# A change to a kernel

A Trainium2 kernel in raw Bass. Each change is traced through the code before it is run; then its result is given, and at the end why.

## The inputs

From the reference program:

~~~python
D_MODEL = 1024
BATCH = 1
SEQ = 1024
DEPTH = 1
DEC_BATCH = 8
DEC_SEQ = 4
PAST_LEN = 1024
PAGE_SIZE = 128
A_HEADS = 8
A_HEAD_DIM = 64
A_ROT_DIM = A_HEAD_DIM // 4
A_PATTERNS = ((128, 1), (512, 4), (2048, 16))
A_MAX_WINDOW = 2048
A_WIDTH = A_HEADS * A_HEAD_DIM
B_HEADS = 8
B_NOPE_DIM = 64
B_ROPE_DIM = 32
B_V_DIM = 64
B_Q_LORA = 384
B_KV_LORA = 256
D_FF = 4 * D_MODEL
PLE_DIM = 256
ROPE_THETA = 500000.0
RMS_EPS = 1e-6
Q_BLOCK = 128
IN_SPLITS = (A_WIDTH, A_WIDTH, A_WIDTH, B_Q_LORA, B_KV_LORA, B_ROPE_DIM, D_MODEL, D_MODEL)
D_IN = sum(IN_SPLITS)
kernel_name = 'hybrid_dilated_mla_decoder_step'
_drawn_inputs = setup_inputs
def setup_inputs(seed: int = 0) -> dict:
    key = jax.random.key(seed)
    ks = jax.random.split(key, 26)
    n_pages = PAST_LEN // PAGE_SIZE
    n_used = DEC_BATCH * n_pages
    n_phys = (5 * n_used + 3) // 4
    wb = min(A_MAX_WINDOW, PAST_LEN)
    f32 = jnp.float32
    def nrm(k, shape, scale=1.0):
        return jax.random.normal(k, shape, f32) * scale
    def gain(k, shape):
        return 1.0 + 0.05 * jax.random.normal(k, shape, f32)
    page_table = jax.random.permutation(ks[6], n_phys)[:n_used].reshape(DEC_BATCH, n_pages).astype(jnp.int32)
    return {
        'x_prompt': nrm(ks[0], (BATCH, SEQ, D_MODEL)),
        'x_sample': nrm(ks[1], (DEC_BATCH, DEC_SEQ, D_MODEL)),
        'cache_win_k': nrm(ks[2], (DEPTH, DEC_BATCH, wb, A_HEADS, A_HEAD_DIM)),
        'cache_win_v': nrm(ks[3], (DEPTH, DEC_BATCH, wb, A_HEADS, A_HEAD_DIM)),
        'cache_ckv': nrm(ks[4], (DEPTH, n_phys, PAGE_SIZE, B_KV_LORA)),
        'cache_kpe': nrm(ks[5], (DEPTH, n_phys, PAGE_SIZE, B_ROPE_DIM)),
        'page_table': page_table,
        'p_prompt': nrm(ks[7], (DEPTH, BATCH, SEQ, PLE_DIM)),
        'p_sample': nrm(ks[8], (DEPTH, DEC_BATCH, DEC_SEQ, PLE_DIM)),
        'g_mix': gain(ks[9], (DEPTH, D_MODEL)),
        'w_in': nrm(ks[10], (DEPTH, D_MODEL, D_IN), D_MODEL ** -0.5),
        'g_q': gain(ks[11], (DEPTH, B_Q_LORA)),
        'w_uq': nrm(ks[12], (DEPTH, B_Q_LORA, B_HEADS * (B_NOPE_DIM + B_ROPE_DIM)), B_Q_LORA ** -0.5),
        'g_kv': gain(ks[13], (DEPTH, B_KV_LORA)),
        'w_uk': nrm(ks[14], (DEPTH, B_KV_LORA, B_HEADS, B_NOPE_DIM), B_KV_LORA ** -0.5),
        'w_uv': nrm(ks[15], (DEPTH, B_KV_LORA, B_HEADS, B_V_DIM), B_KV_LORA ** -0.5),
        'w_oa': nrm(ks[16], (DEPTH, A_WIDTH, D_MODEL), A_WIDTH ** -0.5),
        'w_ob': nrm(ks[17], (DEPTH, B_HEADS * B_V_DIM, D_MODEL), (B_HEADS * B_V_DIM) ** -0.5),
        'w_o': nrm(ks[18], (DEPTH, D_MODEL, D_MODEL), D_MODEL ** -0.5),
        'g_ffn': gain(ks[19], (DEPTH, D_MODEL)),
        'w_up': nrm(ks[20], (DEPTH, D_MODEL, D_FF), D_MODEL ** -0.5),
        'w_down': nrm(ks[21], (DEPTH, D_FF, D_MODEL), D_FF ** -0.5),
        'g_ple': gain(ks[22], (DEPTH, D_MODEL)),
        'w_ple_gate': nrm(ks[23], (DEPTH, D_MODEL, D_MODEL), D_MODEL ** -0.5),
        'w_ple': nrm(ks[24], (DEPTH, PLE_DIM, D_MODEL), PLE_DIM ** -0.5),
        'g_final': gain(ks[25], (D_MODEL,)),
    }
def setup_inputs(seed=0):
    import zlib
    import numpy as np
    out = dict(_drawn_inputs(seed))
    spreads = {}
    factors = {'cache_kpe': 3.624, 'g_q': 8.0, 'g_ple': 22.136}
    for name, (base, spread) in spreads.items():
        noise = np.random.default_rng([zlib.crc32(name.encode()), seed]).standard_normal(out[name].shape)
        drawn = base * np.exp(spread * noise) if base else spread * noise
        out[name] = __import__('jax').numpy.asarray(drawn.astype(out[name].dtype))
    for name, factor in factors.items():
        out[name] = (out[name] * factor).astype(out[name].dtype)
    return out
~~~

## The kernel

This version passes the check below. Parts that the changes do not touch are left out, as marked.

~~~python
from contextlib import ExitStack
from types import SimpleNamespace
import numpy as np
import concourse.bass as bass
from concourse import mybir
F32 = mybir.dt.float32
F32R = mybir.dt.float32r
I32 = mybir.dt.int32
ALU = mybir.AluOpType
ACT = mybir.ActivationFunctionType
AX_X = mybir.AxisListType.X
P = 128
D = 1024
SEQ = 1024
NSEQ, TDEC = 8, 4
NS = NSEQ * TDEC
T = SEQ + NS
NT = SEQ // P + 1
ROWS = [P] * (NT - 1) + [NS]
CH = 352
NCH = T // CH
KD = D // P
# ... lines 23 to 33 left out
EPS = 1e-6
# ... lines 35 to 40 left out
BYTES = 4
# ... lines 42 to 46 left out
RW = RX + KD * T * BYTES
RM = RW + 6 * KD * P * BYTES
TOP = 229368
R_CQ = (TOP - NT * (QL + KL + RD) * BYTES) // 32 * 32 - 64
class Room:
    def __init__(self, nc, start, end=TOP):
        self.nc, self.next, self.end = nc, start, end
    def __call__(self, name, shape, dt=F32):
        size = -(-int(np.prod(shape[1:])) * BYTES // 32) * 32
        assert self.next + size <= self.end, (name, self.next + size, self.end)
        made = self.nc.alloc_sbuf_tensor_at(name, list(shape), dt, offset=self.next)
        self.next += size
        return made
def build(nc, io):
    with ExitStack() as ctx:
        g = SimpleNamespace(nc=nc, **io)
        g.stage_sems = []
        def sem(name):
            g.stage_sems.append(nc.alloc_semaphore(name=name))
            return g.stage_sems[-1]
        g.sem = sem
        g.bank = ctx.enter_context(nc.psum_tensor("bank", [P, 8, 512], F32))
# ... lines 69 to 74 left out
        room = Room(nc, BASE, MAIN)
        g.ident = room("ident", [P, P])
        g.ones = room("ones", [P, P])
        g.nhalf = room("nhalf", [P, 1])
        g.gains = room("gains", [P, 4, KD])
        g.rstd_bc = room("rstd_bc", [P, T])
# ... lines 81 to 85 left out
        room = Room(nc, R1, R2)
        g.h_hi = room("h_hi", [P, KD, T], F32R)
        g.h_lo = room("h_lo", [P, KD, T], F32R)
        room = Room(nc, R_CQ)
# ... lines 90 to 94 left out
        room = Room(nc, R1, R2)
        g.o_hi = room("o_hi", [P, KD, T], F32R)
        g.o_lo = room("o_lo", [P, KD, T], F32R)
        room = Room(nc, R2)
# ... lines 99 to 121 left out
def load_tokens(g):
    nc = g.nc
    room = Room(nc, R2, R_CQ)
# ... lines 125 to 128 left out
    stat = room("stat", [P, NT])
    diag = room("diag", [P, 2, P])
    gain_nat = room("gain_nat", [4 * KD, P])
    consts, x_squared, tr, t_copied, hg_ready, hi_done, lo_done, stat_ready, \
        rstd_ready, diag_ready, bc_full, stored, gain_in, gain_t, set_up, got_gain = map(
            g.sem, ("consts", "x_squared", "tr", "t_copied", "hg_ready", "hi_done",
                    "lo_done", "stat_ready", "rstd_ready", "diag_ready", "bc_full", "stored",
                    "gain_in", "gain_t", "set_up", "got_gain"))
    x_in = [g.sem(f"x_in{j}") for j in range(3)]
    with nc.Block() as block:
        @block.sync
        def _(sp):
            sp.dma_start(g.ident[:, :], g.ident_c).then_inc(consts, 16)
# ... lines 142 to 144 left out
            for t in range(NT):
# ... lines 146 to 149 left out
                sp.dma_start(x_nat[:ROWS[t], t % 3, :], src).then_inc(x_in[t % 3], 16)
# ... lines 151 to 154 left out
        def _(pe):
            pe.wait_ge(consts, 16)
            pe.wait_ge(gain_in, 64)
            pe.transpose(g.bank[:, 7, 0:4 * KD], gain_nat[:, :], g.ident[:4 * KD, :4 * KD]).then_inc(gain_t, 1)
# ... lines 159 to 169 left out
            for t in range(NT):
                pe.wait_ge(diag_ready, t + 1)
                pe.matmul(g.bank[:, 4 + t // 3, (t % 3) * P:(t % 3) * P + ROWS[t]], g.ones[:ROWS[t], :],
                          diag[:ROWS[t], t % 2, :ROWS[t]], start=True, stop=True).then_inc(bc_full, 1)
        @block.vector
        def _(dve):
            dve.memset(g.ones[:, :], 1.0)
            dve.memset(g.nhalf[:, :], -0.5)
            dve.memset(stat[:, :], float(D)).then_inc(set_up, 1)
# ... lines 179 to 181 left out
            for t in range(NT):
                for half in range(2):
# ... lines 184 to 192 left out
                    dve.tensor_tensor(hg[:, n % 2, :, :r], got, gain, ALU.mult).then_inc(hg_ready, 1)
            dve.wait_ge(rstd_ready, 1)
            dve.tensor_scalar(g.rstd8[:, :], g.rstd[:, :], E ** -0.5, None, ALU.mult)
            for t in range(NT):
                if t >= 2:
                    dve.wait_ge(bc_full, t - 1)
                dve.tensor_scalar(diag[:, t % 2, :], g.ident[:, :], g.rstd[:, t:t + 1], None, ALU.mult).then_inc(diag_ready, 1)
            for t in range(NT):
                dve.wait_ge(bc_full, min(NT, 3 * (t // 3) + 3))
                dve.tensor_copy(g.rstd_bc[:, t * P:t * P + ROWS[t]],
                                g.bank[:, 4 + t // 3, (t % 3) * P:(t % 3) * P + ROWS[t]])
        @block.scalar
        def _(act):
            act.wait_ge(set_up, 1)
            for t in range(NT):
# ... lines 208 to 210 left out
                act.activation(square[:ROWS[t], :], x_nat[:ROWS[t], t % 3, :], ACT.Square,
                               accum_out=stat[:ROWS[t], t:t + 1]).then_inc(x_squared, 1)
                for half in range(2):
                    n = 2 * t + half
                    act.wait_ge(hg_ready, n + 1)
                    act.activation(g.h_hi[:, 4 * half:4 * half + 4, t * P:t * P + ROWS[t]], hg[:, n % 2, :, :ROWS[t]],
                                   ACT.Copy).then_inc(hi_done, 1)
        @block.gpsimd
        def _(pool):
            for n in range(2 * NT):
                t, half = divmod(n, 2)
                pool.wait_ge(hi_done, n + 1)
                where = (slice(None), slice(4 * half, 4 * half + 4), slice(t * P, t * P + ROWS[t]))
                pool.tensor_tensor(g.h_lo[where], hg[:, n % 2, :, :ROWS[t]], g.h_hi[where].bitcast(F32),
                                   ALU.subtract).then_inc(lo_done, 1)
            pool.wait_ge(x_squared, NT)
            inverse_root(pool, g, g.rstd[:, :], stat[:, :], 1.0 / D, stat_ready, 1, rstd_ready)
def inverse_root(pool, g, out, total, scale, scaled, at, done):
    pool.tensor_scalar(out, total, scale, EPS, ALU.mult, ALU.add).then_inc(scaled, 1)
    pool.wait_ge(scaled, at)
    half = g.nhalf[:out.shape[0], :].to_broadcast(list(out.shape))
    pool.tensor_tensor(out, out, half, ALU.pow).then_inc(done, 1)
def project_natural(g):
    nc = g.nc
    room = Room(nc, R2, R_CQ)
    w_st = room("wn_st", [P, KD, 512])
    w_hi = room("wn_hi", [P, 2, KD, 512], F32R)
# ... lines 238 to 243 left out
    wn_in, wn_hi, wn_lo, n_full, n_got, roped, tabs, copies, ra_s = map(
        g.sem, ("wn_in", "wn_hi", "wn_lo", "n_full", "n_got", "roped", "tabs", "copies", "ra_s"))
    nat_out = [g.sem(f"nat_out{j}") for j in range(3)]
# ... lines 247 to 251 left out
    with nc.Block() as block:
# ... lines 253 to 266 left out
        def _(pool):
            for b, (c0, n) in enumerate(BLK_COLS):
                pool.wait_ge(wn_in, 16 * (b + 1))
                if b >= 2:
                    pool.wait_ge(n_full, NT * (b - 1))
                pool.tensor_copy(w_hi[:, b % 2, :, :n], w_st[:, :, :n]).then_inc(wn_hi, 1)
                pool.wait_ge(wn_hi, b + 1)
                pool.tensor_tensor(w_lo[:, b % 2, :, :n], w_st[:, :, :n], w_hi[:, b % 2, :, :n].bitcast(F32),
                                   ALU.subtract).then_inc(wn_lo, 1)
        @block.tensor
        def _(pe):
            for s, (b, t) in enumerate(steps):
# ... lines 279 to 283 left out
                toks = slice(t * P, t * P + ROWS[t])
                out = g.bank[:ROWS[t], s % 4, :n]
                for k in range(KD):
                    a, c = g.h_hi[:, k, toks], g.h_lo[:, k, toks]
                    w, v = w_hi[:, b % 2, k, :n], w_lo[:, b % 2, k, :n]
# ... lines 289 to 293 left out
        def _(act):
            for s, (b, t) in enumerate(steps):
                r, n = ROWS[t], BLK_COLS[b][1]
# ... lines 297 to 324 left out
        def _(dve):
            dve.wait_ge(tabs, 32)
            for m, (b, t) in enumerate(stored):
                if b == 4:
                    break
                r = ROWS[t]
                dve.wait_ge(n_got, 2 * NT + m + 1)
                rotate(dve, nat[:r, m % 3, :].rearrange("p (h e) -> p h e", e=E), 8,
                       cos_a[:r, t, :], sin_a[:r, t, :], ra[:r], rb[:r], H, ra_s, 2 * m, roped, m)
def rotate(dve, x, half, cos, sin, ra, rb, heads, step, at, done, turn):
    shape = [x.shape[0], heads, half]
    c, s = cos.unsqueeze(1).to_broadcast(shape), sin.unsqueeze(1).to_broadcast(shape)
    x1, x2 = x[:, :, 0:half], x[:, :, half:2 * half]
    if turn:
        dve.wait_ge(done, turn)
    dve.tensor_tensor(ra[:, 0], x1, c, ALU.mult)
    dve.tensor_tensor(ra[:, 1], x2, c, ALU.mult)
    dve.tensor_tensor(rb[:, 0], x2, s, ALU.mult)
    dve.tensor_tensor(rb[:, 1], x1, s, ALU.mult).then_inc(step, 1)
    dve.wait_ge(step, at + 1)
    dve.tensor_tensor(x1, ra[:, 0], rb[:, 0], ALU.subtract).then_inc(step, 1)
    dve.wait_ge(step, at + 2)
    dve.tensor_tensor(x2, ra[:, 1], rb[:, 1], ALU.add).then_inc(done, 1)
def load_unit(sp, g, j, turn, src, stage_free=None):
    if stage_free is not None:
        sp.wait_ge(g.w_split, stage_free)
    sp.dma_start(g.w_stage[:, j], src).then_inc((g.w_in0, g.w_in1)[j], 16)
def split_unit(pool, g, j, u, turn, chunk_done=None):
# ... lines 353 to 360 stand in the diff
    out = g.bank[:, bank, :CH]
    cols = slice(c * CH, (c + 1) * CH)
    for n, (kw, ka) in enumerate(ks):
        w, v = g.wu_hi[:, j, kw], g.wu_lo[:, j, kw]
        a, b = act_hi[:, ka, cols], act_lo[:, ka, cols]
        pe.matmul(out, w, a, start=n == 0, stop=False)
        pe.matmul(out, w, b, start=False, stop=False)
        last = pe.matmul(out, v, a, start=False, stop=n == len(ks) - 1)
    last.then_inc(g.full, 1)
def unit_room(g, room, tag):
    g.w_stage = room(f"w_stage_{tag}", [P, 2, KD, P])
    g.wu_hi = room(f"wu_hi_{tag}", [P, 2, KD, P], F32R)
    g.wu_lo = room(f"wu_lo_{tag}", [P, 2, KD, P], F32R)
def columns(w, m):
    return w.rearrange("(k p) c -> p k c", p=P)[:, :, bass.ds(m * P, P)]
def in_pairs(eng, n, body):
    body(0)
# ... lines 378 to 381 left out
def project_gates(g):
    nc = g.nc
    room = Room(nc, R2, R_CQ)
    unit_room(g, room, "gates")
    scaled = room("gt_scaled", [P, 2, CH])
    gate = room("gate_out", [P, 2, T])
    n = 2 * KD
    U, C = g.units, g.chunks
    scaled_ready, gate_ready = g.sem("gt_scaled_s"), g.sem("gt_ready")
    gate_out = [g.sem(f"gt_out{j}") for j in range(2)]
    gates = g.w_in[0].rearrange("(k p) c -> p k c", p=P)
    dst = g.gate_d.rearrange("a k p t -> (a k) p t")
    with nc.Block() as block:
        @block.sync
        def _(sp):
            def pair(i):
                for j in range(2):
                    load_unit(sp, g, j, None, gates[:, :, bass.ds(i * 256 + GATE_COL + j * P, P)],
                              None if first(i) else U + i * 2 + j - 1)
            in_pairs(sp, n, pair)
        @block.gpsimd
        def _(pool):
            def pair(i):
                for j in range(2):
                    split_unit(pool, g, j, i * 2 + U + j, i + g.turns, None if first(i) else i * 6 + C + 3 * j - 3)
            in_pairs(pool, n, pair)
        @block.tensor
        def _(pe):
            def pair(i):
                for j in range(2):
                    pe.wait_ge(g.w_split, i * 2 + U + j + 1)
                    for c in range(NCH):
                        if not first(i):
                            pe.wait_ge(g.free, i * 6 + C + 3 * j + c - 5)
                        multiply_chunk(pe, g, 3 * j + c, j, c, [(k, k) for k in range(KD)], g.h_hi, g.h_lo)
            in_pairs(pe, n, pair)
        @block.vector
        def _(dve):
            def pair(i):
                for q in range(6):
                    c = q % 3
                    dve.wait_ge(g.full, i * 6 + C + q + 1)
                    if not (first(i) and q < 2):
                        dve.wait_ge(gate_ready, i * 6 + q - 1)
                    dve.tensor_tensor(scaled[:, q % 2, :], g.bank[:, q, :CH], g.rstd_bc[:, c * CH:(c + 1) * CH],
                                      ALU.mult).then_inc(g.free, 1)
            in_pairs(dve, n, pair)
        @block.scalar
        def _(act):
            def pair(i):
                for q in range(6):
# ... lines 433 to 436 left out
                    act.activation(gate[:, j, c * CH:(c + 1) * CH], scaled[:, q % 2, :], ACT.Sigmoid).then_inc(gate_ready, 1)
                    if c == NCH - 1:
# ... lines 439 to 446 left out
def project_latents(g):
    nc = g.nc
    room = Room(nc, R1, R2)
    w_uq = room("w_uq_sb", [P, 3, H * BH])
    w_uk = room("w_uk_sb", [P, 2, H * E])
    cq_t = room("cq_t", [P, 3, T])
# ... lines 453 to 460 left out
    stat = room("lat_stat", [P, 2, NT])
    root = room("lat_root", [P, 2, NT])
    root_q = room("lat_root_q", [P, NT])
    w_ukt = room("w_ukt", [E, H, 2, P])
    (l_in, l_set, squared, scaled, rooted, rq_done, normed, turned, l_step, out_s, cq_full, cq_got,
     ck_full, ck_got, uk_full, uk_got, qf, qg, qr, qt, qtg, kf, kg, vf, vg, lf) = map(g.sem, (
# ... lines 467 to 469 left out
    with nc.Block() as block:
        @block.sync
        def _(sp):
# ... lines 473 to 477 left out
            sp.dma_start(g_kv[:, :], g.g_kv[0:1, :].to_broadcast([P, KL])).then_inc(l_in, 16)
            sp.dma_start(g_q[:, :], g.g_q[0].rearrange("(k p) -> p k", p=P), allow_slow_non_contiguous=True).then_inc(l_in, 16)
            for t in range(NT):
# ... lines 481 to 485 left out
                else:
                    sp.dma_start(g.ckv_sample[0].rearrange("n t c -> (n t) c"), g.ckv[:NS, t, :KL]).then_inc(out_s, 16)
                    sp.dma_start(g.kpe_sample[0].rearrange("n t c -> (n t) c"), g.ckv[:NS, t, KL:]).then_inc(out_s, 16)
            sp.wait_ge(out_s, 32 * NT)
        @block.scalar
        def _(act):
            act.wait_ge(l_set, 1)
            for t in range(NT):
                r = ROWS[t]
                for which, (x, w) in enumerate(((g.cq, QL), (g.ckv, KL))):
                    if t or which:
                        act.wait_ge(squared, 2 * t + which)
                    act.activation(square[:r, :w], x[:r, t, :w], ACT.Square,
                                   accum_out=stat[:r, which, t:t + 1]).then_inc(squared, 1)
        @block.gpsimd
        def _(pool):
            pool.wait_ge(squared, 2 * NT)
            inverse_root(pool, g, root[:, 0, :], stat[:, 0, :], 1.0 / QL, scaled, 1, rooted)
            inverse_root(pool, g, root[:, 1, :], stat[:, 1, :], 1.0 / KL, scaled, 2, rooted)
        @block.vector
        def _(dve):
            dve.memset(stat[:, :, :], float(QL)).then_inc(l_set, 1)
            dve.wait_ge(l_in, 7 * 16)
            for t in range(NT):
                r = ROWS[t]
                rotate(dve, g.ckv[:r, t, KL:].rearrange("p (h e) -> p h e", h=1), 16, cos_b[:r, t, :],
                       sin_b[:r, t, :], ra[:r, :, 0:1], rb[:r, :, 0:1], 1, l_step, 2 * t, turned, t)
            dve.wait_ge(rooted, 2)
            dve.tensor_scalar(root_q[:, :], root[:, 0, :], BH ** -0.5, None, ALU.mult).then_inc(rq_done, 1)
            for t in range(NT):
                r = ROWS[t]
                dve.scalar_tensor_tensor(g.ckv[:r, t, :KL], g.ckv[:r, t, :KL], root[:r, 1, t:t + 1],
                                         g_kv[:r, :], ALU.mult, ALU.mult).then_inc(normed, 1)
            for t in range(NT):
# ... lines 520 to 522 left out
                dve.tensor_tensor(cq_t[:, :, toks], g.bank[:, t % 2, :3 * P].rearrange("p (k c) -> p k c", k=3)[:, :, :r],
                                  g_q[:, :].unsqueeze(2).to_broadcast([P, 3, r]), ALU.mult).then_inc(cq_got, 1)
# ... lines 525 to 538 left out
        def _(pe):
# ... lines 540 to 552 left out
            for t in range(NT):
# ... lines 554 to 560 left out
                pe.transpose(g.bank[:w, 2 + t % 2, 2 * P:2 * P + r], g.ckv[:r, t, c0:], g.ident[:r, :r]).then_inc(ck_full, 1)
# ... lines 562 to 654 left out
def attend_prompt(g, kind):
    nc = g.nc
    window = kind == "window"
    room = Room(nc, R2 if window else g.room_b)
    sem = lambda name: g.sem(f"{kind[0]}_{name}")
# ... lines 660 to 673 left out
    mask_in, s_full, s_got, negated, e_done, inv_done, p_ready, t_full, t_got, o_full, o_hi_s, o_got = map(sem, (
# ... lines 675 to 685 left out
    with nc.Block() as block:
        @block.sync
        def _(sp):
            sp.dma_start(mask[:, :, :], g.mask_w_c if window else g.mask_b_c).then_inc(mask_in, 16)
# ... lines 690 to 730 left out
        def _(dve):
            def largest(s):
# ... lines 733 to 743 left out
                dve.tensor_scalar(top[:, s % 2, 1:2], top[:, s % 2, 0:1], -1.0, None, ALU.mult).then_inc(negated, 1)
            def divide(s):
# ... lines 746 to 750 left out
                dve.tensor_scalar(prob[:, s % 2, :w], prob[:, s % 2, :w], top[:, s % 2, 3:4], None, ALU.mult).then_inc(p_ready, 1)
# ... lines 752 to 791 left out
def load_window(g, room, q_t, k_t, v):
    nc = g.nc
    nat = room("win_nat", [P, 2, NT - 1, H * E // 2])
    wq_in, wv_in, wt_full, wt_got = map(g.sem, ("wq_in", "wv_in", "wt_full", "wt_got"))
# ... lines 796 to 798 left out
        def _(sp):
            for m, (x, half) in enumerate(jobs):
                if m >= 2:
                    sp.wait_ge(wt_full, 4 * (m - 1))
                src = (g.q_d, g.k_d)[x][:SEQ, half * 256:(half + 1) * 256]
                sp.dma_start(nat[:, m % 2], src.rearrange("(t p) c -> p t c", p=P)).then_inc(wq_in, 16)
                sp.wait_ge(wq_in, 16 * (m + 1))
            sp.dma_start(v[:, :, :], g.v_d[:SEQ, :].rearrange("(t p) c -> p t c", p=P)).then_inc(wv_in, 16)
            sp.wait_ge(wv_in, 16)
# ... lines 808 to 827 left out
        def _(dve):
            for n in range(16):
                take(dve, n, dve.tensor_copy)
def attend_sample(g, kind):
# ... lines 832 to 837 left out
    room = Room(nc, R2, TOP if window else g.room_kept)
    sem = lambda name: g.sem(f"{tag}_{name}")
# ... lines 840 to 863 left out
    (c_in, new_full, new_got, q_set, k_full, k_got, s_full, s_got, negated, e_done, inv_done, p_ready,
     pt_full, pt_got, o_full, o_taken, ot_full, ot_got, o_hi_s, o_lo_s) = map(sem, (
         "c_in", "new_full", "new_got", "q_set", "k_full", "k_got", "s_full", "s_got", "negated", "e_done",
         "inv_done", "p_ready", "pt_full", "pt_got", "o_full", "o_taken", "ot_full", "ot_got", "o_hi", "o_lo"))
    kv_in = [sem(f"kv_in{j}") for j in range(2)]
# ... lines 869 to 871 left out
    with nc.Block() as block:
# ... lines 873 to 898 left out
        def _(pe):
# ... lines 900 to 919 left out
            for s in range(NSEQ):
# ... lines 921 to 944 left out
                pe.transpose(g.bank[:TDEC, 5, tiles * NS:(tiles + 1) * NS], prob[:, tiles * P:], g.ident[:NS, :NS]).then_inc(pt_full, 1)
# ... lines 946 to 950 left out
                pe.matmul(g.bank[:NS, 6, :vcols], prob_t[:TDEC, tiles, :], v_new[:, s, :], start=False, stop=True).then_inc(o_full, 1)
# ... lines 952 to 990 left out
        def _(dve):
# ... lines 992 to 999 left out
            if window:
# ... lines 1001 to 1003 left out
                for h in range(H):
                    lo, k = E * (h % 2), h // 2
                    dve.tensor_copy(q_rows[lo:lo + E, k, :, h, :],
                                    g.bank[lo:lo + E, 7, k * NS:(k + 1) * NS].rearrange("p (s t) -> p s t", s=NSEQ))
# ... lines 1008 to 1013 left out
            for s in range(NSEQ):
# ... lines 1015 to 1017 left out
                dve.tensor_tensor_reduce(out=masked[:, :], in0=scores_flat, in1=mask[:, :], scale=1.0, scalar=FLOOR,
                                         op0=ALU.add, op1=ALU.max, accum_out=top[:, 0:1]).then_inc(s_got, 1)
                dve.wait_ge(s_got, s + 1)
                dve.tensor_scalar(top[:, 1:2], top[:, 0:1], -1.0, None, ALU.mult).then_inc(negated, 1)
# ... lines 1022 to 1026 left out
                dve.tensor_scalar(prob[:, :], prob[:, :], top[:, 3:4], None, ALU.mult).then_inc(p_ready, 1)
# ... lines 1028 to 1030 left out
                dve.tensor_copy(prob_t[:, :tiles, :].rearrange("p a b -> p (a b)"), g.bank[:, 5, :tiles * NS])
                dve.tensor_copy(prob_t[:TDEC, tiles, :], g.bank[:TDEC, 5, tiles * NS:(tiles + 1) * NS]).then_inc(pt_got, 1)
# ... lines 1033 to 1035 left out
                dve.tensor_copy(o_nat[:, :], g.bank[:NS, 6, :vcols]).then_inc(o_taken, 1)
                dve.wait_ge(ot_full, s + 1)
                if window:
                    at = SEQ + s * TDEC
                    for odd in range(2):
                        lo = E * odd
                        src = g.bank[lo:lo + E, 7, 0:160].rearrange("p (a c) -> p a c", c=NS + 2 * TDEC)[:, :, odd * TDEC:(odd + 1) * TDEC]
# ... lines 1043 to 1047 left out
                else:
                    dve.tensor_copy(o_t[:, :, :, s, :], g.bank[:, 7, :2 * NS].rearrange("p (c h t) -> p c h t", c=2, h=H)).then_inc(ot_got, 1)
            if not window:
                dve.wait_ge(ot_full, NSEQ + 1)
                for odd in range(2):
                    lo = E * odd
                    src = g.bank[lo:lo + E, 5 + odd, :P].rearrange("p (a c) -> p a c", a=4)
                    place = (slice(lo, lo + E), slice(H // 2, H), slice(SEQ, T))
# ... lines 1056 to 1058 left out
def finish(g):
    nc = g.nc
    room = Room(nc, R2, RX)
    g.z_hi = room("z_hi", [P, KD, T], F32R)
    g.z_lo = room("z_lo", [P, KD, T], F32R)
    unit_room(g, Room(nc, RW, RM), "fin")
    merge_branches(g)
    room = Room(nc, R1, R2)
    g.h_hi = room("h2_hi", [P, KD, T], F32R)
    g.h_lo = room("h2_lo", [P, KD, T], F32R)
    g.x = Room(nc, RX, RW)("x_res", [P, KD, T])
    room = Room(nc, RM)
    g.hg = room("f_hg", [P, 2, CH])
    g.sq = room("f_sq", [P, CH])
    g.tmp = room("f_tmp", [P, 2, CH])
    g.f_hg_s, g.f_hi_s, g.f_lo_s, g.f_sq_s, g.f_acc_s = map(g.sem, ("f_hg_s", "f_hi_s", "f_lo_s", "f_sq_s", "f_acc_s"))
    residual_stage(g, "wo", g.w_o[0], g.z_hi, g.z_lo, 1, load_x=True)
    token_factors(g, "ffn")
    room = Room(nc, R2, RX)
    g.a_hi = room("a_hi", [P, KD, T], F32R)
    g.a_lo = room("a_lo", [P, KD, T], F32R)
    for f in range(NF):
        up_stage(g, f)
        residual_stage(g, f"down{f}", g.w_down[0, f * D:(f + 1) * D, :], g.a_hi, g.a_lo, 2 if f == NF - 1 else None)
# ... lines 1083 to 1085 left out
def merge_branches(g):
    nc = g.nc
    room = Room(nc, RX, RW)
    gate = room("m_gate", [P, 2, 2, T])
    part = room("m_part", [P, 2, 2, CH])
    z = room("m_z", [P, 2, CH])
    U, C = g.units, g.chunks
    gate_in = [g.sem(f"m_gate_in{j}") for j in range(2)]
    m_w_in = [g.sem(f"m_w_in{j}") for j in range(2)]
    m_prod, m_z, m_hi, m_lo = map(g.sem, ("m_prod", "m_z_s", "m_hi", "m_lo"))
    src = g.gate_d.rearrange("a k p t -> k p a t")
    with nc.Block() as block:
        @block.sync
        def _(sp):
            def pair(i):
                for j in range(2):
                    if not first(i):
                        sp.wait_ge(g.w_split, i * 2 + U + j - 1)
                    for half, w in enumerate((g.w_oa, g.w_ob)):
                        sp.dma_start(g.w_stage[:, j, 4 * half:4 * half + 4, :],
                                     w[0].rearrange("(k p) c -> p k c", p=P)[:, :, bass.ds(i * 256 + j * P, P)]).then_inc(m_w_in[j], 16)
                    if not first(i):
                        sp.wait_ge(m_z, i * 6 + 3 * j - 3)
                    sp.dma_start(gate[:, j], src[bass.ds(i * 2 + j, 1)].rearrange("k p a t -> p (k a) t")).then_inc(gate_in[j], 16)
            in_pairs(sp, KD, pair)
        @block.gpsimd
        def _(pool):
            def lows(i, j):
                for c in range(NCH):
                    q = 3 * j + c
                    pool.wait_ge(m_hi, i * 6 + q + 1)
                    cols = slice(c * CH, (c + 1) * CH)
                    where = (slice(None), bass.ds(i * 2 + j, 1), cols)
                    pool.tensor_tensor(g.z_lo[where], z[:, q % 2:q % 2 + 1, :], g.z_hi[where].bitcast(F32), ALU.subtract).then_inc(m_lo, 1)
            def pair(i):
                for j in range(2):
                    u = i * 2 + U + j
# ... lines 1123 to 1130 stand in the diff
                        lows(i, 0)
                    elif not first(i):
                        lows(i - 1, 1)
            in_pairs(pool, KD, pair)
            lows(KD // 2 - 1, 1)
        @block.tensor
        def _(pe):
            def pair(i):
                for j in range(2):
                    pe.wait_ge(g.w_split, i * 2 + U + j + 1)
                    for c in range(NCH):
                        for half in range(2):
                            q = 2 * c + half
                            if not (first(i) and j == 0):
                                pe.wait_ge(g.free, i * 12 + C + 6 * j + q - 5)
                            multiply_chunk(pe, g, q, j, c, [(4 * half + k, 4 * half + k) for k in range(4)], g.o_hi, g.o_lo)
            in_pairs(pe, KD, pair)
        @block.vector
        def _(dve):
            def pair(i):
                for j in range(2):
                    dve.wait_ge(gate_in[j], i * 16 + 16)
                    for c in range(NCH):
                        q = 3 * j + c
                        for half in range(2):
                            dve.wait_ge(g.full, i * 12 + C + 2 * q + half + 1)
                            dve.tensor_tensor(part[:, q % 2, half, :], g.bank[:, 2 * c + half, :CH],
                                              gate[:, j, half, c * CH:(c + 1) * CH], ALU.mult).then_inc(g.free, 1)
# ... lines 1159 to 1161 left out
                        dve.tensor_tensor(z[:, q % 2, :], part[:, q % 2, 0, :], part[:, q % 2, 1, :], ALU.add).then_inc(m_z, 1)
            in_pairs(dve, KD, pair)
        @block.scalar
        def _(act):
            def pair(i):
                for q in range(6):
                    j, c = divmod(q, 3)
                    act.wait_ge(m_z, i * 6 + q + 1)
                    act.activation(g.z_hi[:, bass.ds(i * 2 + j, 1), c * CH:(c + 1) * CH], z[:, q % 2:q % 2 + 1, :], ACT.Copy).then_inc(m_hi, 1)
            in_pairs(act, KD, pair)
    g.units += KD
    g.chunks += 6 * KD
def residual_stage(g, name, w, act_hi, act_lo, gain, load_x=False):
    nc = g.nc
    U, C, V, G, S = g.units, g.chunks, g.turns, g.grown, g.squares
    x_in = g.sem("x_res_in") if load_x else None
    cleared = g.sem(f"{name}_cleared")
    with nc.Block() as block:
        @block.sync
        def _(sp):
            if load_x:
                sp.dma_start(g.x[:, :, :], g.xt_d).then_inc(x_in, 16)
            def pair(i):
                for j in range(2):
                    load_unit(sp, g, j, None, columns(w, i * 2 + j), None if first(i) else i * 2 + U + j - 1)
            in_pairs(sp, KD, pair)
        @block.gpsimd
        def _(pool):
            def pair(i):
                for j in range(2):
                    split_unit(pool, g, j, i * 2 + U + j, i + V, None if first(i) else i * 6 + C + 3 * j - 3)
                    if gain is not None:
                        if j == 1:
                            low_parts(pool, g, g.h_hi, g.h_lo, i, 0, G)
                        elif not first(i):
                            low_parts(pool, g, g.h_hi, g.h_lo, i - 1, 1, G)
            in_pairs(pool, KD, pair)
            if gain is not None:
                low_parts(pool, g, g.h_hi, g.h_lo, KD // 2 - 1, 1, G)
        @block.tensor
        def _(pe):
            multiply_units(pe, g, KD, U, C, act_hi, act_lo)
        @block.vector
        def _(dve):
            dve.memset(g.sq[:, :], 0.0)
            if gain is not None:
                dve.memset(g.rstd_bc[:, :], 0.0).then_inc(cleared, 1)
# ... lines 1209 to 1211 left out
            def pair(i):
                for q in range(6):
                    j, c = divmod(q, 3)
                    x = g.x[:, bass.ds(i * 2 + j, 1), c * CH:(c + 1) * CH]
                    dve.wait_ge(g.full, i * 6 + C + q + 1)
                    dve.tensor_tensor(x, g.bank[:, q:q + 1, :CH], x, ALU.add).then_inc(g.free, 1)
                    if gain is not None:
# ... lines 1219 to 1221 left out
                        dve.tensor_scalar(g.hg[:, q % 2:q % 2 + 1, :], x, g.gains[:, gain, bass.ds(i * 2 + j, 1)], None,
                                          ALU.mult).then_inc(g.f_hg_s, 1)
                        add_square(dve, g, g.rstd_bc, c, i * 6 + S + q + 1)
            in_pairs(dve, KD, pair)
        @block.scalar
        def _(act):
            if gain is None:
                return
            def pair(i):
                for q in range(6):
                    j, c = divmod(q, 3)
                    act.wait_ge(g.free, i * 6 + C + q + 1)
                    square_chunk(act, g, g.x[:, bass.ds(i * 2 + j, 1), c * CH:(c + 1) * CH], i * 6 + S + q, first(i) and q == 0 and S == 0)
                    high_part(act, g, g.h_hi, i, j, q, G)
            in_pairs(act, KD, pair)
# ... lines 1237 to 1242 left out
def multiply_units(pe, g, n, U, C, act_hi, act_lo):
    def pair(i):
        for j in range(2):
            pe.wait_ge(g.w_split, i * 2 + U + j + 1)
            for c in range(NCH):
# ... lines 1248 to 1251 left out
def square_chunk(act, g, x, at, none_before):
    if not none_before:
        act.wait_ge(g.f_acc_s, at)
    act.activation(g.sq[:, :].unsqueeze(1), x, ACT.Square).then_inc(g.f_sq_s, 1)
def add_square(dve, g, total, c, at):
    dve.wait_ge(g.f_sq_s, at)
    cols = slice(c * CH, (c + 1) * CH)
    dve.tensor_tensor(total[:, cols], total[:, cols], g.sq[:, :], ALU.add).then_inc(g.f_acc_s, 1)
def high_part(act, g, hi, i, j, q, G):
    c = q % 3
    act.wait_ge(g.f_hg_s, i * 6 + G + q + 1)
    act.activation(hi[:, bass.ds(i * 2 + j, 1), c * CH:(c + 1) * CH], g.hg[:, q % 2:q % 2 + 1, :], ACT.Copy).then_inc(g.f_hi_s, 1)
def low_parts(pool, g, hi, lo, i, j, G):
    for c in range(NCH):
        q = 3 * j + c
        pool.wait_ge(g.f_hi_s, i * 6 + G + q + 1)
        where = (slice(None), bass.ds(i * 2 + j, 1), slice(c * CH, (c + 1) * CH))
# ... lines 1269 to 1291 stand in the diff
    w = g.w_up[0, :, f * D:(f + 1) * D]
    with nc.Block() as block:
        @block.sync
        def _(sp):
            def pair(i):
                for j in range(2):
                    load_unit(sp, g, j, None, columns(w, i * 2 + j), None if first(i) else i * 2 + U + j - 1)
            in_pairs(sp, KD, pair)
        @block.gpsimd
        def _(pool):
            def pair(i):
                for j in range(2):
                    split_unit(pool, g, j, i * 2 + U + j, i + V, None if first(i) else i * 6 + C + 3 * j - 3)
                    if j == 1:
                        low_parts(pool, g, g.a_hi, g.a_lo, i, 0, G)
                    elif not first(i):
                        low_parts(pool, g, g.a_hi, g.a_lo, i - 1, 1, G)
            in_pairs(pool, KD, pair)
            low_parts(pool, g, g.a_hi, g.a_lo, KD // 2 - 1, 1, G)
        @block.tensor
        def _(pe):
            multiply_units(pe, g, KD, U, C, g.h_hi, g.h_lo)
        @block.vector
        def _(dve):
            def pair(i):
                for q in range(6):
                    c = q % 3
                    dve.wait_ge(g.full, i * 6 + C + q + 1)
                    dve.tensor_tensor(g.tmp[:, q % 2, :], g.bank[:, q, :CH], g.rstd_bc[:, c * CH:(c + 1) * CH], ALU.mult).then_inc(g.free, 1)
# ... lines 1321 to 1323 left out
                    dve.scalar_tensor_tensor(g.hg[:, q % 2, :], g.tmp[:, q % 2, :], 0.0, g.tmp[:, q % 2, :],
                                             ALU.max, ALU.mult).then_inc(g.f_hg_s, 1)
            in_pairs(dve, KD, pair)
        @block.scalar
        def _(act):
            def pair(i):
                for q in range(6):
                    high_part(act, g, g.a_hi, i, q // 3, q, G)
            in_pairs(act, KD, pair)
# ... lines 1333 to 1336 left out
def embedding_stage(g):
    nc = g.nc
    room = Room(nc, R2, RX)
    p_nat = room("p_nat", [P, 2, PLE])
    p_t = room("p_t", [P, 2, 2, P])
    p_hi = room("p_hi", [P, 2, T], F32R)
    p_lo = room("p_lo", [P, 2, T], F32R)
    w_ple = room("w_ple_sb", [P, 2, D])
    wp_hi = room("w_ple_hi", [P, 2, D], F32R)
    wp_lo = room("w_ple_lo", [P, 2, D], F32R)
    g.total = room("final_total", [P, T])
    gate = room("ple_gate", [P, 2, CH])
    wp_stat = room("wp_stat", [P, 2, 2, P], F32R)
    wp_stat_lo = room("wp_stat_lo", [P, 2, 2, P], F32R)
    p_in = [g.sem(f"p_in{j}") for j in range(2)]
    wp_in, wp_h, wp_l, p_full, p_got, p_high, p_low, total_set = map(
        g.sem, ("wp_in", "wp_h", "wp_l", "p_full", "p_got", "p_high", "p_low", "total_set"))
    with nc.Block() as block:
        @block.sync
        def _(sp):
            sp.dma_start(w_ple[:, :, :], g.w_ple[0].rearrange("(k p) c -> p k c", p=P)).then_inc(wp_in, 16)
            for t in range(NT):
                if t >= 2:
                    sp.wait_ge(p_full, t - 1)
                src = g.p_prompt[0, 0, t * P:(t + 1) * P, :] if t < NT - 1 else g.p_sample[0].rearrange("s t c -> (s t) c")
                sp.dma_start(p_nat[:ROWS[t], t % 2, :], src).then_inc(p_in[t % 2], 16)
        @block.tensor
        def _(pe):
            for t in range(NT):
                r = ROWS[t]
                pe.wait_ge(p_in[t % 2], 16 * (t // 2 + 1))
                if t >= 2:
                    pe.wait_ge(p_got, t - 1)
                for k in range(2):
                    last = pe.transpose(g.bank[:, t % 2, k * P:k * P + r], p_nat[:r, t % 2, k * P:(k + 1) * P], g.ident[:r, :r])
                last.then_inc(p_full, 1)
        @block.vector
        def _(dve):
            dve.memset(g.total[:, :], 0.0).then_inc(total_set, 1)
            for t in range(NT):
                r = ROWS[t]
                dve.wait_ge(p_full, t + 1)
                if t >= 2:
                    dve.wait_ge(p_low, t - 1)
                dve.tensor_copy(p_t[:, t % 2, :, :r], g.bank[:, t % 2, :2 * P].rearrange("p (k c) -> p k c", k=2)[:, :, :r]).then_inc(p_got, 1)
            dve.wait_ge(wp_h, 1)
            dve.tensor_tensor(wp_lo[:, :, :], w_ple[:, :, :], wp_hi[:, :, :].bitcast(F32), ALU.subtract).then_inc(wp_l, 1)
        @block.scalar
        def _(act):
            act.wait_ge(wp_in, 16)
            act.activation(wp_hi[:, :, :], w_ple[:, :, :], ACT.Copy).then_inc(wp_h, 1)
            for t in range(NT):
                act.wait_ge(p_got, t + 1)
                act.activation(p_hi[:, :, t * P:t * P + ROWS[t]], p_t[:, t % 2, :, :ROWS[t]], ACT.Copy).then_inc(p_high, 1)
        @block.gpsimd
        def _(pool):
            for t in range(NT):
                pool.wait_ge(p_high, t + 1)
                where = (slice(None), slice(None), slice(t * P, t * P + ROWS[t]))
                pool.tensor_tensor(p_lo[where], p_t[:, t % 2, :, :ROWS[t]], p_hi[where].bitcast(F32), ALU.subtract).then_inc(p_low, 1)
    U, C, V, G, S = g.units, g.chunks, g.turns, g.grown, g.squares
    ps_ready, ps_gate, ps_prod, ps_x, ps_done = map(g.sem, ("ps_ready", "ps_gate", "ps_prod", "ps_x", "ps_done"))
    with nc.Block() as block:
        @block.sync
        def _(sp):
            def pair(i):
                for j in range(2):
                    load_unit(sp, g, j, None, columns(g.w_ple_gate[0], i * 2 + j), None if first(i) else i * 2 + U + j - 1)
            in_pairs(sp, KD, pair)
        @block.gpsimd
        def _(pool):
            def pair(i):
                for j in range(2):
                    split_unit(pool, g, j, i * 2 + U + j, i + V, None if first(i) else i * 12 + C + 6 * j - 6)
            in_pairs(pool, KD, pair)
        @block.tensor
        def _(pe):
            for m in range(KD):
                j = m % 2
                pe.wait_ge(g.w_split, U + m + 1)
                for c in range(NCH):
# ... lines 1418 to 1422 left out
                    out = g.bank[:, 2 * c + 1, :CH]
                    for k in range(2):
                        w, v = wp_hi[:, k, m * P:(m + 1) * P], wp_lo[:, k, m * P:(m + 1) * P]
                        a, b = p_hi[:, k, c * CH:(c + 1) * CH], p_lo[:, k, c * CH:(c + 1) * CH]
# ... lines 1427 to 1429 left out
                    last.then_inc(g.full, 1)
        @block.vector
        def _(dve):
            def pair(i):
                for q in range(6):
                    j, c = divmod(q, 3)
                    cols = slice(c * CH, (c + 1) * CH)
                    x = g.x[:, bass.ds(i * 2 + j, 1), cols]
                    dve.wait_ge(g.full, i * 12 + C + 2 * q + 1)
                    dve.tensor_tensor(g.tmp[:, q % 2, :], g.bank[:, 2 * c, :CH], g.rstd_bc[:, cols], ALU.mult).then_inc(g.free, 1)
                    dve.wait_ge(g.full, i * 12 + C + 2 * q + 2)
                    dve.wait_ge(ps_gate, i * 6 + q + 1)
                    dve.tensor_tensor(g.hg[:, q % 2, :], g.bank[:, 2 * c + 1, :CH], gate[:, q % 2, :], ALU.mult).then_inc(g.free, 1)
                    dve.wait_ge(g.free, i * 12 + C + 2 * q + 2)
                    dve.tensor_tensor(x, x, g.hg[:, q % 2:q % 2 + 1, :], ALU.add).then_inc(ps_x, 1)
                    add_square(dve, g, g.total, c, i * 6 + S + q + 1)
                    dve.tensor_scalar(x, x, g.gains[:, 3, bass.ds(i * 2 + j, 1)], None, ALU.mult).then_inc(ps_done, 1)
            in_pairs(dve, KD, pair)
        @block.scalar
        def _(act):
            def pair(i):
                for q in range(6):
                    j, c = divmod(q, 3)
                    act.wait_ge(g.free, i * 12 + C + 2 * q + 1)
                    if not (first(i) and q < 2):
                        act.wait_ge(ps_x, i * 6 + q - 1)
                    act.activation(gate[:, q % 2, :], g.tmp[:, q % 2, :], ACT.Sigmoid).then_inc(ps_gate, 1)
                    act.wait_ge(ps_x, i * 6 + q + 1)
                    square_chunk(act, g, g.x[:, bass.ds(i * 2 + j, 1), c * CH:(c + 1) * CH], i * 6 + S + q, False)
            in_pairs(act, KD, pair)
# ... lines 1460 to 1463 left out
def write_outputs(g):
    nc = g.nc
    room = Room(nc, R1, R2)
    y = room("y_nat", [P, 3, D])
    stat = room("y_stat", [P, NT])
    root = room("y_root", [P, NT])
    sums, s_set, scaled, rooted, y_full, y_got = map(g.sem, ("y_sums", "y_set", "y_scaled", "y_rooted", "y_full", "y_got"))
    y_out = [g.sem(f"y_out{j}") for j in range(3)]
    with nc.Block() as block:
# ... lines 1473 to 1486 left out
        def _(dve):
            dve.memset(stat[:, :], float(D)).then_inc(s_set, 1)
            dve.wait_ge(s_set, 1)
            dve.wait_ge(sums, 1)
            dve.tensor_copy(stat[:, :NT - 1], g.bank[:, 7, :NT - 1])
            dve.tensor_copy(stat[:NS, NT - 1:], g.bank[:NS, 7, NT - 1:NT]).then_inc(s_set, 1)
        @block.gpsimd
        def _(pool):
            pool.wait_ge(s_set, 2)
            inverse_root(pool, g, root[:, :], stat[:, :], 1.0 / D, scaled, 1, rooted)
        @block.scalar
        def _(act):
            act.wait_ge(rooted, 1)
            for t in range(NT):
                r = ROWS[t]
                act.wait_ge(y_full, t + 1)
                if t >= 3:
                    act.wait_ge(y_out[t % 3], 16 * (t // 3))
                act.activation(y[:r, t % 3, :], g.bank[:r, 2 * (t % 3):2 * (t % 3) + 2, :].rearrange("p a b -> p (a b)"),
                               ACT.Copy, scale=root[:r, t:t + 1]).then_inc(y_got, 1)
        @block.sync
        def _(sp):
            for t in range(NT):
                sp.wait_ge(y_got, t + 1)
                dst = g.y_prompt[0, t * P:(t + 1) * P, :] if t < NT - 1 else g.y_sample.rearrange("s t d -> (s t) d")
                sp.dma_start(dst, y[:ROWS[t], t % 3, :]).then_inc(y_out[t % 3], 16)
            for j in range(3):
                sp.wait_ge(y_out[j], 16 * len(range(j, NT, 3)))
# ... lines 1515 to 1560 left out
~~~

## The check

Each version is built for the chip and then run in the instruction-level simulator with its race detector on. The run must end, and the outputs must be finite and agree with the reference within bounds. A version can fail by a data race, a semaphore race, a deadlock, NaN or inf, wrong values, a read of memory that it has not written, or a refusal by the build. The simulator fills memory that was never written with NaN and refuses most reads of bytes that still belong to an earlier tile.

## Change 1, to the kernel above

~~~diff
--- before.py
+++ after.py
@@ -353,8 +353,7 @@
     pool.wait_ge((g.w_in0, g.w_in1)[j], turn * 16 + 16)
     if chunk_done is not None:
         pool.wait_ge(g.full, chunk_done)
-    pool.wait_ge(g.w_in0, 16)
-    pool.tensor_copy(g.wu_hi[:, j], g.w_stage[:, j]).then_inc(g.w_hi, 1)
+    pool.tensor_tensor(g.wu_hi[:, j], g.w_stage[:, j], g.ones[:, 0:1].unsqueeze(2).to_broadcast([P, KD, P]), ALU.mult).then_inc(g.w_hi, 1)
     pool.wait_ge(g.w_hi, u + 1)
     pool.tensor_tensor(g.wu_lo[:, j], g.w_stage[:, j], g.wu_hi[:, j].bitcast(F32), ALU.subtract).then_inc(g.w_split, 1)
 def multiply_chunk(pe, g, bank, j, c, ks, act_hi, act_lo):
@@ -1123,8 +1122,7 @@
                     pool.wait_ge(m_w_in[j], i * 32 + 32)
                     if not first(i):
                         pool.wait_ge(g.full, i * 12 + C + 6 * j - 6)
-                    pool.wait_ge(g.w_in0, 16)
-                    pool.tensor_copy(g.wu_hi[:, j], g.w_stage[:, j]).then_inc(g.w_hi, 1)
+                    pool.tensor_tensor(g.wu_hi[:, j], g.w_stage[:, j], g.ones[:, 0:1].unsqueeze(2).to_broadcast([P, KD, P]), ALU.mult).then_inc(g.w_hi, 1)
                     pool.wait_ge(g.w_hi, u + 1)
                     pool.tensor_tensor(g.wu_lo[:, j], g.w_stage[:, j], g.wu_hi[:, j].bitcast(F32), ALU.subtract).then_inc(g.w_split, 1)
                     if j == 1:
@@ -1269,23 +1267,41 @@
         pool.tensor_tensor(lo[where], g.hg[:, q % 2:q % 2 + 1, :], hi[where].bitcast(F32), ALU.subtract).then_inc(g.f_lo_s, 1)
 def token_factors(g, name):
     nc = g.nc
-    full, mean, root = (g.sem(f"{name}_{n}") for n in ("sum_full", "mean", "root"))
+    room = Room(nc, RM + 6 * CH * BYTES)
+    stat = room(f"{name}_stat", [P, NT])
+    diag = room(f"{name}_diag", [P, 2, P])
+    summed, stat_set, scaled, rooted, diag_ready, bc_full = (
+        g.sem(f"{name}_{n}") for n in ("summed", "stat_set", "scaled", "rooted", "diag", "bc_full"))
     with nc.Block() as block:
         @block.tensor
         def _(pe):
-            for c in range(NCH):
-                pe.matmul(g.bank[:, c, :CH], g.ones[:, :], g.rstd_bc[:, c * CH:(c + 1) * CH], start=True, stop=True).then_inc(full, 1)
+            for t in range(NT):
+                last = pe.matmul(g.bank[:ROWS[t], 7, t:t + 1], g.rstd_bc[:, t * P:t * P + ROWS[t]], g.ones[:, 0:1], start=True, stop=True)
+            last.then_inc(summed, 1)
+            for t in range(NT):
+                pe.wait_ge(diag_ready, t + 1)
+                pe.matmul(g.bank[:, 4 + t // 4, (t % 4) * P:(t % 4) * P + ROWS[t]], g.ones[:ROWS[t], :],
+                          diag[:ROWS[t], t % 2, :ROWS[t]], start=True, stop=True).then_inc(bc_full, 1)
+        @block.gpsimd
+        def _(pool):
+            pool.wait_ge(stat_set, 2)
+            inverse_root(pool, g, stat[:, :], stat[:, :], 1.0 / D, scaled, 1, rooted)
         @block.vector
         def _(dve):
-            for c in range(NCH):
-                dve.wait_ge(full, c + 1)
-                dve.tensor_scalar(g.rstd_bc[:, c * CH:(c + 1) * CH], g.bank[:, c, :CH], 1.0 / D, EPS, ALU.mult, ALU.add).then_inc(mean, 1)
-        @block.gpsimd
-        def _(pool):
-            for c in range(NCH):
-                pool.wait_ge(mean, c + 1)
-                cols = g.rstd_bc[:, c * CH:(c + 1) * CH]
-                pool.tensor_tensor(cols, cols, g.nhalf[:, :].to_broadcast([P, CH]), ALU.pow).then_inc(root, 1)
+            dve.memset(stat[:, :], float(D)).then_inc(stat_set, 1)
+            dve.wait_ge(stat_set, 1)
+            dve.wait_ge(summed, 1)
+            dve.tensor_copy(stat[:, :NT - 1], g.bank[:, 7, :NT - 1])
+            dve.tensor_copy(stat[:NS, NT - 1:], g.bank[:NS, 7, NT - 1:NT]).then_inc(stat_set, 1)
+            dve.wait_ge(rooted, 1)
+            for t in range(NT):
+                if t >= 2:
+                    dve.wait_ge(bc_full, t - 1)
+                dve.tensor_scalar(diag[:, t % 2, :], g.ident[:, :], stat[:, t:t + 1], None, ALU.mult).then_inc(diag_ready, 1)
+            for b in range(3):
+                a, z = 512 * b, min(512 * (b + 1), T)
+                dve.wait_ge(bc_full, min(NT, 4 * b + 4))
+                dve.tensor_copy(g.rstd_bc[:, a:z], g.bank[:, 4 + b, :z - a])
 def up_stage(g, f):
     nc = g.nc
     U, C, V, G = g.units, g.chunks, g.turns, g.grown
~~~

### Trace

1. The hunks, in order.
 - `split_unit`: drops `pool.wait_ge(g.w_in0, 16)` and turns the Pool copy into `wu_hi[:, j]` into a multiply of `w_stage[:, j]` by a broadcast of `g.ones[:, 0:1]`.
 - `merge_branches`: the same two edits, behind `m_w_in[j]`.
 - `token_factors`, allocations: new `stat` [128, 9] and `diag` [128, 2, 128] at `RM + 6 * CH * BYTES`; six semaphores instead of three.
 - `token_factors`, PE: nine one-column matmuls into bank 7, then nine diagonal matmuls into banks 4, 5 and 6.
 - `token_factors`, Pool: `inverse_root` in place on `stat`.
 - `token_factors`, DVE: memset, two copies, nine `diag` writes, three copies into `rstd_bc`.

2. Does the dropped wait order anything in `split_unit`? An earlier line on Pool is `pool.wait_ge((g.w_in0, g.w_in1)[j], turn * 16 + 16)`. For j = 0 this already asks for at least 16 on `w_in0`. For j = 1 the data comes under `w_in1`, and Pool passed the j = 0 wait earlier in program order. In `merge_branches`, `pool.wait_ge(m_w_in[j], i * 32 + 32)` covers two DMAs of 16 each on that slot: 32 at i = 0, 64 at i = 1, 128 at i = 3. The `w_in0` threshold of 16 was reached back in the gates stage. Nothing is lost.

3. Is the new multiply legal? `g.ones[:, 0:1].unsqueeze(2)` is [128, 1, 1], and broadcasting gives [128, 8, 128], the shape of `w_stage[:, j]` and `wu_hi[:, j]`. All operands are in SBUF, so the rule in the Trainium skill's PSUM page that GpSimd cannot touch PSUM is met. An F32R output of a Pool `tensor_tensor` from F32 inputs is what the following `wu_lo` line also makes. Multiplying by 1.0 preserves the value before the output conversion, so hi plus lo still represents the weight.

4. Are the bytes of `g.ones` written? `dve.memset(g.ones[:, :], 1.0)` in `load_tokens` writes them. The tensor lies between BASE and MAIN, while later stage rooms printed start at R1, R2, RX, RW, RM or `room_b`/`room_kept`. The memset is in an earlier Block.

5. Neighbours on Pool: the multiply increments `w_hi`, then `pool.wait_ge(g.w_hi, u + 1)` precedes the subtract that reads `wu_hi`. Reuse of slot j by a later unit waits on `g.full` through `chunk_done`, e.g. in the gates at i = 1, j = 0: 6 + C - 3 = C + 3, the three chunks of unit 0. PE ran those only after `w_split`, hence after the older subtract. The order is kept.

6. Do `stat` and `diag` collide with live data? `f_hg` is 2·352·4 = 2816 bytes, `f_sq` 1408, `f_tmp` 2816: RM to RM + 7040. The new room starts at RM + 8448. `stat` takes 36 bytes rounded to 64, `diag` 1024, ending at RM + 9536. `w_stage`, `wu_hi` and `wu_lo` fill exactly 24576 bytes from RW to RM. `g.x` is in RX to RW. There is no overlap. The growth past the old end is 2496 bytes; the definitions of R1 and RX are left out, so the total against TOP cannot be formed.

7. The sums. For t = 0, `g.rstd_bc[:, 0:128]` is stationary (K = 128, M = 128) and `g.ones[:, 0:1]` moving (N = 1), giving [128, 1] in bank 7 column 0: the sum over partitions for each token. t = 4 reads columns 512 to 639 into column 4. t = 8 reads columns 1024 to 1055 into partitions 0 to 31 of column 8. Each is `start=True, stop=True`. Does a later start damage earlier columns? By the Trainium skill's PSUM page, `first_mm` clears bits, not data, and none of these columns is accumulated again. `rstd_bc` was finished by `add_square` in the previous Block.

8. Is one increment on the last matmul enough? The Trainium skill's TensorE page states that matmuls finish in program order, so `summed` at 1 covers all nine. DVE waits for it before reading bank 7: `[:, :8]` is written by t = 0 to 7 on all partitions, and `[:32, 8]` by t = 8. No unwritten PSUM is read.

9. The `stat` chain. The memset raises `stat_set` to 1; DVE waits for 1, then copies, and the second copy raises it to 2. Could Pool pass with the first copy unfinished? Both copies are on DVE, a strict FIFO queue per the PSUM page, and its VectorE page says the next op starts when the pipe has drained, barring instructions that are not held. Both copies read PSUM from partition 0 and write SBUF from partition 0, so the pair is not separated by quadrants. The first copy covers eight columns and is ahead in the same pipeline; the second's completion follows it. Only Pool's `stat_set` wait of 2 can release the root, and both increments come from one engine.

10. In-place root: `tensor_scalar(out, total, ...)` with out = total is element by element. `wait_ge(scaled, 1)` precedes the pow, which raises `rooted`. Partitions 32 to 127 of column 8 hold 1024, giving 1 + EPS, so the pow is finite. `nhalf` broadcasts to [128, 9].

11. The diagonal loop. t = 0 and 1 fill slots 0 and 1. t = 2 waits `bc_full` 1, so matmul 0 has read slot 0; t = 5 waits 4; t = 8 waits 7, and matmul 6 was the last reader of slot 0. PE waits `diag_ready` 1 to 9. DVE needs `bc_full` t - 1 and PE needs `diag_ready` t + 1, so each makes progress: no cycle. DVE waits for `rooted` before reading `stat`.

12. Broadcast shapes: `g.ones[:ROWS[t], :]` has K rows and M = 128; the moving operand is [K, K]. Output for t = 3 is bank 4 columns 384 to 511, t = 4 is bank 5 columns 0 to 127, t = 7 is bank 5 columns 384 to 511, t = 8 is bank 6 columns 0 to 31. Each entry is one diagonal value plus zeros.

13. Evacuation: b = 0 takes columns 0 to 511 after `bc_full` 4; b = 1 takes 512 to 1023 after 8; b = 2 takes 1024 to 1055 after 9, a width of 32. Could DVE and PE meet in a bank? While DVE reads bank 4, PE can only be in bank 5 or 6; after 8 only bank 6; after 9 none. Bank 7 was read before the first `diag_ready`, so there is no collision.

14. Does overwriting `rstd_bc` race the sums? DVE passed `summed` first, and the diagonal matmuls do not read it. The result has the layout `up_stage` consumes: token along the free axis, the same value on all partitions. The divisor 1/D and EPS match the removed code.

15. Semaphores: all six are fresh for each name, each incremented by one engine. The increase is three per call; how the driver recycles `stage_sems` is left out.

16. Weighing: no ordering, value or coverage fault was found. The riskiest new access is the DVE overwrite of `rstd_bc`, closed by `dve.wait_ge(summed, 1)`. The remaining doubt is the unprinted space total and the semaphore count. The forecast is that the version passes.

Verdict before the run: it passes the check (chance of passing: 88 in 100).

### Result

The version passed the check.

## Why change 1 passed

A near version was refused by the build:

~~~text
AssertionError: tensor_tensor on nc.gpsimd: max with in0 dt.float32, in1 dt.float32 and out dt.float32r has no Pool-engine datapath: with a floating-point out the Pool engine runs only pow, or add, subtract and mult on floating-point inputs (neuron-cc: NCC_IBIR766 "the Pool engine only supports pow/add/subtract/mult for float TensorTensor", or NCC_IXCG966 / NCC_IXCG083 when in0 is a 32- or 64-bit integer); use nc.vector.tensor_tensor
  line 406, in _: in_pairs(pool, n, pair)
  line 376, in in_pairs: body(0)
  line 405, in pair: split_unit(pool, g, j, i * 2 + U + j, i + g.turns, None if first(i) else i * 6 + C + 3 * j - 3)
[cut]
~~~

From that version to this one:

~~~diff
--- before.py
+++ after.py
@@ -354,5 +354,5 @@
     if chunk_done is not None:
         pool.wait_ge(g.full, chunk_done)
-    pool.tensor_tensor(g.wu_hi[:, j], g.w_stage[:, j], g.w_stage[:, j], ALU.max).then_inc(g.w_hi, 1)
+    pool.tensor_tensor(g.wu_hi[:, j], g.w_stage[:, j], g.ones[:, 0:1].unsqueeze(2).to_broadcast([P, KD, P]), ALU.mult).then_inc(g.w_hi, 1)
     pool.wait_ge(g.w_hi, u + 1)
     pool.tensor_tensor(g.wu_lo[:, j], g.w_stage[:, j], g.wu_hi[:, j].bitcast(F32), ALU.subtract).then_inc(g.w_split, 1)
@@ -1123,5 +1123,5 @@
                     if not first(i):
                         pool.wait_ge(g.full, i * 12 + C + 6 * j - 6)
-                    pool.tensor_tensor(g.wu_hi[:, j], g.w_stage[:, j], g.w_stage[:, j], ALU.max).then_inc(g.w_hi, 1)
+                    pool.tensor_tensor(g.wu_hi[:, j], g.w_stage[:, j], g.ones[:, 0:1].unsqueeze(2).to_broadcast([P, KD, P]), ALU.mult).then_inc(g.w_hi, 1)
                     pool.wait_ge(g.w_hi, u + 1)
                     pool.tensor_tensor(g.wu_lo[:, j], g.w_stage[:, j], g.wu_hi[:, j].bitcast(F32), ALU.subtract).then_inc(g.w_split, 1)
~~~

The version holds. Its easiest place to break is the new Pool write of `g.wu_hi[:, j]`, an F32R tensor, in `split_unit` and in `merge_branches`. The near version used `ALU.max` of `g.w_stage[:, j]` with itself there, and the build refused it: the message says that with a floating-point out the Pool engine "runs only pow, or add, subtract and mult on floating-point inputs". The present line keeps the same in0 and out, takes `g.ones[:, 0:1]` broadcast to [P, KD, P] as in1, and uses `ALU.mult`, which that rule allows. Multiplying by 1.0 leaves the weight unchanged before the F32R conversion, and the later `ALU.subtract` still forms the low part.

The removed `pool.wait_ge(g.w_in0, 16)` is not what guards the stage data. `turn * 16 + 16` and `m_w_in[j]` at `i * 32 + 32` do that.

The other risk is `token_factors` overwriting `g.rstd_bc`. The nine sum matmuls read it, `last.then_inc(summed, 1)` follows the ninth, and the Trainium skill's TensorE page says matmuls complete in program order. `dve.wait_ge(summed, 1)` therefore orders the overwrite. The near version's run was refused at build, so it shows nothing about this second part.

The trace in hindsight. The forecast was right. One detail is false: step 4 lists `room_kept` among the starts of rooms, while `Room(nc, R2, TOP if window else g.room_kept)` uses it as an end; that room starts at R2, so the step's conclusion stands. Steps 3, 8 and 14 decide it: shape and engine for the multiply, then `summed` before the overwrite of `rstd_bc`. Step 3 closed the legality by likeness to the `wu_lo` line, a subtract. The stronger reason is the operation list in the message, which names mult.

Step 9 infers completion order of the two copies from FIFO issue and their starts; the pass does not settle it for the chip. Step 2's remark on the gates stage, step 6's unformed total and step 15's recycling rest on left-out lines. The pass settles the space and the semaphore count for this build. The recounted sizes hold: 7040, 8448, 9536 and 2496 bytes.

To carry over. When a Pool copy that writes an F32R tensor is replaced by a `tensor_tensor`, check the operation itself against the Pool list in the build message (pow, or add, subtract and mult on floating-point inputs), as well as shapes and memory.
